# A change to a kernel

A Trainium2 kernel in raw Bass. Each change is traced through the code before it is run; then its result is given, and at the end why.

## The inputs

From the reference program:

~~~python
D_MODEL = 1024
BATCH = 1
SEQ = 512
DEPTH = 1
MLSTM_HEADS = 4
MLSTM_WIDTH = D_MODEL
MLSTM_VDIM = MLSTM_WIDTH // MLSTM_HEADS
MLSTM_QKDIM = MLSTM_VDIM // 2
MLSTM_CONV = 4
MLSTM_CHUNK = 64
S5_WIDTH = D_MODEL // 2
S5_GROUP = 16
S5_GROUPS = S5_WIDTH // S5_GROUP
S5_STATE = 64
S5_DT_MIN = 1e-3
S5_DT_MAX = 1e-1
FFN_HIDDEN = ((8 * D_MODEL // 3 + 127) // 128) * 128
FFN_CONV = 3
ALPHA = (2.0 * DEPTH) ** 0.25
BETA = (8.0 * DEPTH) ** -0.25
LN_EPS = 1e-5
IN_SIZES = (MLSTM_WIDTH, MLSTM_WIDTH, MLSTM_HEADS, MLSTM_HEADS, S5_WIDTH, D_MODEL, D_MODEL)
IN_WIDTH = sum(IN_SIZES)
IN_SPLITS = tuple(int(s) for s in np.cumsum(IN_SIZES)[:-1])
F_OFF = 2 * MLSTM_WIDTH + MLSTM_HEADS
_first_inputs = first_inputs
_narrow_inputs = first_inputs
D_MIX = D_MODEL
ATT_HEADS = 8
HEAD_DIM = 64
D_ATT = ATT_HEADS * HEAD_DIM
D_CONV = D_MIX - D_ATT
DILATED_PATTERNS = ((128, 1), (512, 4), (2048, 16))
ROPE_THETA = 500000.0
ROT_DIM = HEAD_DIM // 4
CONV_WIDTH = 31
def setup_inputs(seed=0):
    out = dict(first_inputs(seed))
    for name, value in second_inputs(seed + 1).items():
        if name != "x":
            out[name + "_2"] = value
    return out
def setup_inputs(seed=0):
    import zlib
    import numpy as np
    out = dict(_drawn_inputs(seed))
    spreads = {}
    factors = {'mem_2': 4.172,
     'norm_mix_g_2': 8.0,
     'conv_b_2': 8.0,
     'conv_ln_g_2': 8.0,
     'conv_ln_b_2': 8.0,
     'norm_x_g_2': 8.0,
     'norm_mem_g_2': 8.0,
     'w_xq_2': 4.916,
     'w_xk_2': 4.942,
     'w_xv_2': 3.941,
     'w_xo_2': 3.923,
     'norm_mlp_g_2': 37.452,
     'norm_final_g_2': 7.784}
    for name, (base, spread) in spreads.items():
        noise = np.random.default_rng([zlib.crc32(name.encode()), seed]).standard_normal(out[name].shape)
        drawn = base * np.exp(spread * noise) if base else spread * noise
        out[name] = __import__('jax').numpy.asarray(drawn.astype(out[name].dtype))
    for name, factor in factors.items():
        out[name] = (out[name] * factor).astype(out[name].dtype)
    return out
~~~

## The kernel

This version passes the check below. Parts that the changes do not touch are left out, as marked.

~~~python
import concourse.bass as bass
from concourse import mybir
from contextlib import ExitStack
import math
import numpy as np
F32 = mybir.dt.float32
F32R = mybir.dt.float32r
ALU = mybir.AluOpType
ACT = mybir.ActivationFunctionType
AX = mybir.AxisListType
P = 128
S = 512
TT = S // P
D = 1024
KD = D // P
# ... lines 16 to 20 left out
S5G = 16
S5P = 64
# ... lines 23 to 28 stand in the diff
OFF_XM, OFF_OM, OFF_GATE = 0, D, 2 * D
OFF_US = OFF_GATE + 2 * H1
OFF_GA = OFF_US + S5W
OFF_GB = OFF_GA + D
H2 = 8
HD2 = 64
DA = H2 * HD2
AT = DA // P
CW = 31
HALO = (CW - 1) // 2
NMEM = 256
MT = NMEM // P
XH = 4
XD = D // XH
DFF = 4 * D
UT = DFF // P
EPS = 1e-6
# ... lines 46 to 60 left out
class Queue:
    def __init__(self, engine, sem):
        self.engine, self.sem, self.count, self.waited = engine, sem, 0, {}
    def wait(self, *marks):
        for m in marks:
            if m is None:
                continue
            if isinstance(m, list):
                self.wait(*m)
                continue
            sem, value = m
            if self.waited.get(id(sem), 0) < value:
                self.waited[id(sem)] = value
                self.engine.wait_ge(sem, value)
    def do(self, make, *marks):
        self.wait(*marks)
        self.count += 1
        make(self.engine).then_inc(self.sem, 1)
        return (self.sem, self.count)
    def step(self, make, *marks):
        return self.do(make, (self.sem, self.count) if self.count else None, *marks)
    def quiet(self, make, *marks):
        self.wait(*marks)
        make(self.engine)
    def dma(self, make, sem, *marks):
        self.wait(*marks)
        sem[1] += 16
        make(self.engine).then_inc(sem[0], 16)
        return (sem[0], sem[1])
    def now(self):
        return (self.sem, self.count) if self.count else None
class Core:
    def __init__(self, nc, ctx):
        self.nc, self.ctx = nc, ctx
# ... lines 95 to 97 left out
        self.pool = Queue(nc.gpsimd, self.sem("pool_done"))
        self.sync = Queue(nc.sync, self.sem("sync_done"))
        self.bank = [ctx.enter_context(nc.psum_tensor(f"bank{i}", [P, 512], F32)) for i in range(8)]
        self.bank_free = [None] * 8
        self.acc_turn = 0
        self.acc = [0, 1, 2, 3]
        self.misc_turn = 0
# ... lines 105 to 112 stand in the diff
    def next_misc(self):
        self.misc_turn = (self.misc_turn + 1) % len(self.misc)
        return self.misc[self.misc_turn]
def build(nc, io, out):
    with ExitStack() as ctx:
# ... lines 118 to 120 left out
        bank, bank_free = k.bank, k.bank_free
        x_tok = k.sb("x_tok", [P, TT, D])
        h_hi = k.sb("h_hi", [P, KD, S], F32R)
        h_lo = k.sb("h_lo", [P, KD, S], F32R)
# ... lines 125 to 132 left out
        NSCR = 3
        scr = k.sb("scr", [P, NSCR, 512])
        half = k.sb("half", [P, 4, KD])
        mod = k.sb("mod", [P, 4 * KD])
        stats = k.sb("stats", [P, 16, 6])
        mv = k.sb("mv", [P, 16, 2])
        sm = k.sb("sm", [P, 8, 16])
        aeT = k.sb("aeT", [P, TT, 36])
        grow = k.sb("grow", [P, D])[:, :]
        def part(buf, at, *shape):
            n = 1
            for s_ in shape:
                n *= s_
            v = buf[:, at:at + n]
            if len(shape) == 2:
                return v.rearrange("p (a b) -> p a b", a=shape[0])
            if len(shape) == 3:
                return v.rearrange("p (a b c) -> p a b c", a=shape[0], b=shape[1])
            return v
        def col(name, i=0, n=1, p0=0, p1=P):
            at = COL_AT[name] + i
            return cols[p0:p1, at:at + n]
        const_sem = [k.sem("const_loaded"), 0]
        x_sem = [k.sem("x_loaded"), 0]
        side_sem = [k.sem("side_loaded"), 0]
        act.dma(lambda e: e.dma_start(x_tok[:, :, :], io["x"][0].rearrange("(t p) d -> p t d", p=P)), x_sem)
        x_loaded = (x_sem[0], x_sem[1])
        act.dma(lambda e: e.dma_start(cols[:, :], io["cols"]), const_sem)
        act.dma(lambda e: e.dma_start(ident[:, :], io["ident"]), const_sem)
        act.dma(lambda e: e.dma_start(causal[:, :], io["causal"]), const_sem)
# ... lines 163 to 171 left out
        def load(parts):
# ... lines 173 to 175 left out
            for src, (a, b) in parts:
                v = raw[:, i, at:at + a * b].rearrange("p (a b) -> p a b", a=a)
                mark = sync.dma(lambda e: e.dma_start(v, src), raw_sem[i], raw_free[i])
# ... lines 179 to 181 left out
        class Block:
            def __init__(self, parts, body):
                self.parts, self.body, self.next, self.slot, self.over = parts, body, None, None, False
            def fetch(self):
                if self.slot is not None:
                    return
                _, i, mark, n = load(self.parts)
# ... lines 189 to 195 left out
            def run(self):
# ... lines 197 to 207 left out
                pe.wait(self.ready)
# ... lines 209 to 211 left out
        def chain(*lists):
            every = [b for l in lists for b in l]
# ... lines 214 to 222 stand in the diff
                if i < n - 1:
                    pe.quiet(f)
            return pe.do(f)
        def both(hi, lo):
            def at(i, t=None):
                s_ = slice(0, hi.shape[2]) if t is None else slice(t * P, (t + 1) * P)
                return hi[:, i, s_], lo[:, i, s_]
            return at
        def w_cols(w, kt, c, n=P):
            return w[0:kt * P, c:c + n].rearrange("(k p) c -> p k c", p=P), (kt, n)
        def feature_blocks(w, c0, ncols, kt, acts, ready, n, consume):
            def make(m):
# ... lines 235 to 257 stand in the diff
                                pe.quiet(lambda e: e.matmul(ps, ah, wv[0][:, i, :], start=first, stop=False))
                                pe.quiet(lambda e: e.matmul(ps, ah, wv[1][:, i, :], start=False, stop=False))
                                f = lambda e: e.matmul(ps, al, wv[0][:, i, :], start=False, stop=final)
                                if i < gn - 1:
# ... lines 262 to 270 stand in the diff
            pe.wait(bank_free[b], const_loaded, marks)
            for i, s_ in enumerate(srcs):
                f = lambda e, i=i, s_=s_: e.transpose(bank[b][0:s_.shape[1], i * P:i * P + s_.shape[0]], s_,
                                                      ident[0:s_.shape[0], 0:s_.shape[0]])
                if i < len(srcs) - 1:
                    pe.quiet(f)
            done = pe.do(f)
            return b, done
# ... lines 279 to 285 left out
        def row_stats(xs, width, marks, at=0, halves=(0, 1)):
            nb = (width + 511) // 512
            w_ = width // nb
            for t, xt in enumerate(xs):
                for j in range(nb):
                    if j in halves:
                        dve.do(lambda e: e.bn_stats(stats[:, (at + t) * nb + j, :], xt[:, j * w_:(j + 1) * w_]), marks)
            for t in range(len(xs)):
                m = dve.step(lambda e: e.bn_aggr(mv[:, at + t, :], stats[:, (at + t) * nb:(at + t + 1) * nb, :].rearrange("p a b -> p (a b)")))
            return m
        def row_scale(n, eps, rms, at, row):
            mean, var = mv[:, at:at + n, 0], mv[:, at:at + n, 1]
            v, y, t_ = (sm[:, row + i, at:at + n] for i in range(3))
            if rms:
                dve.step(lambda e: e.tensor_tensor(t_, mean, mean, ALU.mult))
                m = dve.step(lambda e: e.scalar_tensor_tensor(v, t_, eps, var, ALU.add, ALU.add))
            else:
                m = dve.step(lambda e: e.tensor_scalar(v, var, eps, None, ALU.add))
            return inv_sqrt(v, y, t_, m)
        def normalise(xs, outs, width, eps, rms, marks, at=0, row=0, by_act=False):
# ... lines 306 to 321 left out
        scr_free = [None] * NSCR
# ... lines 323 to 327 left out
        def split_scaled(src, hi, lo, scale, *marks):
            m = act.do(lambda e: e.activation(hi, src, ACT.Copy, scale=scale), *marks)
            return dve.do(lambda e: e.scalar_tensor_tensor(lo, src, scale, hi.bitcast(F32), ALU.mult, ALU.subtract), m, *marks)
        def turn_scaled(xn, marks, dst, scale, bias, tiles=TT, nf=KD, func=ACT.Identity, f0=0):
# ... lines 332 to 357 left out
            def step(kk):
                src = io["w_ada"][0, kk * P:(kk + 1) * P, part_ * D:(part_ + 1) * D].rearrange("(k p) c -> p k c", p=P)
                (wv,), slot, mark, _ = load([(src, (1, D))])
                if kk == 0:
                    m = dve.step(lambda e: e.tensor_scalar(acc, wv[:, 0, :], c_act[:, kk:kk + 1], None, ALU.mult), mark, c_ready)
                else:
                    m = dve.step(lambda e: e.scalar_tensor_tensor(acc, wv[:, 0, :], c_act[:, kk:kk + 1], acc, ALU.mult, ALU.add), mark)
                raw_free[slot] = m
                if kk == KD - 1:
                    last(m)
            return [lambda kk=kk: step(kk) for kk in range(KD)]
        def ada_cols(part_, at, plus1, ready):
            def last(m):
                b = k.next_misc()
                pe.wait(bank_free[b], m, ones_set)
# ... lines 373 to 394 left out
        def side():
            return (side_sem[0], side_sem[1])
        def load_rows(dst, src, *marks):
            act.dma(lambda e: e.dma_start(dst, src.partition_broadcast(P)), side_sem, *marks)
# ... lines 399 to 406 left out
        xn = part(s5a, 6912, TT, D)
        marks = normalise([x_tok[:, t, :] for t in range(TT)], [xn[:, t, :] for t in range(TT)], D, LN_EPS, False, x_loaded, by_act=True)
        mod1 = []
        for step in ada_cols(0, 0, 0.0, mod1) + ada_cols(1, KD, 1.0, mod1):
            step()
        act.wait(mod1)
        dve.wait(mod1)
        h_ready = turn_scaled(xn, marks, (h_hi, h_lo), lambda f: mod[:, KD + f:KD + f + 1], lambda f: mod[:, f:f + 1])
        xn_free = pe.now()
        h_at = both(h_hi, h_lo)
        w_in = io["w_in"][0]
        def project(name, c0, ncols, dst):
            marks = [None] * (ncols // P)
            def consume(m, ps, done):
                marks[m] = act.do(lambda e: e.activation(dst[:, m, :], ps, ACT.Identity, bias=col(name, m)), done)
                return marks[m]
# ... lines 423 to 436 left out
        gb_done, s5_over, ys_ready, branch_done = {}, [], [], []
        gb_blocks = feature_blocks(w_in, OFF_GB, D, KD, h_at, h_ready, S, gb_tile)
        def glu_block(m_):
# ... lines 440 to 450 stand in the diff
                bank_free[bg] = m
                tg = act.do(lambda e: e.activation(branch[:, m_, :], branch[:, m_, :], ACT.Tanh), gb_done[m_])
# ... lines 453 to 457 left out
        branch_blocks = [glu_block(m_) for m_ in range(KD)]
        chain(us_blocks, xm_blocks, gb_blocks, gate_block, branch_blocks)
        for b_ in us_blocks:
# ... lines 461 to 474 left out
        for i, nm in enumerate(("s5_b_re", "s5_b_im")):
            act.dma(lambda e, i=i, nm=nm: e.dma_start((b_re, b_im)[i], io[nm][0].rearrange("g p c -> (g p) c").rearrange("(j p) c -> p j c", p=P)), side_sem)
        for i, nm in enumerate(("s5_c_re", "s5_c_im")):
            for d_ in range(2):
                act.dma(lambda e, i=i, nm=nm, d_=d_: e.dma_start(c_nat[i][:, :, d_, :], io[nm][0].rearrange("g c p -> (g c) p").rearrange("(j p) s -> p j s", p=P)), side_sem)
        act.dma(lambda e: e.dma_start(iota, io["iota"]), side_sem)
# ... lines 481 to 547 left out
        dve.wait(b_turned, pads, xn_free, c_turned)
        act.wait(s5_loaded)
        Y5 = 3
        k.acc = [0, 1, 2]
# ... lines 552 to 580 left out
        def s5_out(j, n5, n6):
# ... lines 582 to 585 left out
            pe.wait(c_turned, n5, bank_free[Y5] if q == 0 else None)
# ... lines 587 to 629 left out
        k.acc = [0, 1, 2, 3]
# ... lines 631 to 633 left out
        for q_ in (act, dve, pool):
            q_.wait(s5_over)
# ... lines 636 to 640 left out
        rows = k.sb("rows", [P, 6, S], F32, heads)
        rows8, sel = rows[:, 2, :], rows[:, 4, :]
        ys_at = both(ys_hi, ys_lo)
# ... lines 644 to 649 left out
        moved = act.dma(lambda e: e.dma_start(rows[hi, 2, :], rows8[H1:2 * H1, :]), move_sem, act.now())
# ... lines 651 to 674 left out
        act.dma(lambda e: e.dma_start(sel[0:H1, :], io["sel"]), side_sem, negA)
# ... lines 676 to 688 left out
        bt, done = transpose4([rows[0:36, 0, t * P:(t + 1) * P] for t in range(TT)], [floor_ready, negA])
# ... lines 690 to 696 left out
        for h in range(H1):
            (wq, wk), slot, mark, _ = load([(w_[h].rearrange("(k p) c -> p k c", p=P), (2, DK)) for w_ in wqk])
            for n_, (wv_, dst) in enumerate(((wq, q_all), (wk, k_all))):
                b = k.next_misc()
                pe.wait(mark, xc_marks[2 * h], xc_marks[2 * h + 1], bank_free[b])
# ... lines 702 to 713 left out
        k.misc = [5, 6, 7]
        hm_marks = []
        s_of, w_of = {}, {}
        def head_weights(h):
# ... lines 718 to 723 left out
            act.wait(m, aeT_ready)
# ... lines 725 to 743 left out
        def head_values(h):
            W = WS[h % 2]
            for i in range(TT):
                b = k.next_misc()
                pe.wait(bank_free[b], s_of[h][i], v_marks)
# ... lines 749 to 759 left out
        def head_norm(h):
# ... lines 761 to 772 left out
            dve.wait(m, hm_marks)
# ... lines 774 to 787 left out
        k.misc = [4, 5, 6, 7]
        fill(len(fillers))
        free_now = lambda: [pe.now(), dve.now(), act.now(), pool.now()]
        heads.close()
# ... lines 792 to 801 stand in the diff
        brow, gain_row, bias_row = (part(rows_m, D * i, D) for i in range(3))
# ... lines 803 to 805 left out
        rows1 = side()
# ... lines 807 to 817 left out
        om_blocks = feature_blocks(w_in, OFF_OM, D, KD, h_at, h_ready, S, gate_heads)
        y_marks, ga_of = [], {}
# ... lines 820 to 823 left out
        def ya_tile(m_, ps, done):
# ... lines 825 to 829 left out
            y_marks.append(m)
# ... lines 831 to 840 stand in the diff
                r = dve.do(lambda e: e.tensor_tensor(sv, ps, grow[:, s_], ALU.mult), done, g_ready, scr_free[i])
# ... lines 842 to 847 left out
                    return r
# ... lines 849 to 889 stand in the diff
        tmp_f = k.sb("tmp_f", [P, TT * D], F32, ffn)
        brow, gain_row, bias_row = (part(rows_f, D * i, D) for i in range(3))
        load_rows(brow, io["b_ada"][0, 5 * D:6 * D])
# ... lines 893 to 903 stand in the diff
        pool.quiet(lambda e: e.memset(gp[0][:, 0:2], 0.0))
        z0 = pool.do(lambda e: e.memset(gp[1][:, 0:2], 0.0))
        gate_done, gp_free, cv_free = {}, [None, None], [None, None]
        def ffn_gate(m_, ps, done):
            i = m_ % 2
            m = act.do(lambda e: e.activation(gp[i][:, 2:S + 2], ps, ACT.Copy), done, gp_free[i], z0)
            w_ = lambda j: col("fconv_w", j * FT + m_)
            dve.do(lambda e: e.tensor_scalar(cv[i], gp[i][:, 0:S], w_(0), col("fconv_b", m_), ALU.mult, ALU.add), m, cv_free[i])
            dve.step(lambda e: e.scalar_tensor_tensor(cv[i], gp[i][:, 1:S + 1], w_(1), cv[i], ALU.mult, ALU.add))
            m2 = dve.step(lambda e: e.scalar_tensor_tensor(cv[i], gp[i][:, 2:S + 2], w_(2), cv[i], ALU.mult, ALU.add))
            gp_free[i] = m2
            gate_done[m_] = act.do(lambda e: e.activation(cv[i], cv[i], ACT.Gelu_apprx_tanh), m2)
            return m
        f_marks = {0: [], 1: []}
        act_free = [[], []]
        def ffn_val(m_, ps, done):
            i = m_ % 2
            half_, f = divmod(m_, FH)
            r = dve.do(lambda e: e.tensor_tensor(cv[i], cv[i], ps, ALU.mult), done, gate_done[m_])
            m = split_scaled(cv[i], act_hi[:, f, :], act_lo[:, f, :], 1.0, r, act_free[half_])
# ... lines 924 to 988 stand in the diff
                m = act.do(lambda e: e.activation(v2[:, t, :], ps, ACT.Copy), done)
# ... lines 990 to 1000 left out
            dve.do(lambda e: e.tensor_tensor(rt[:, 3], x1, sn, ALU.mult))
# ... lines 1002 to 1009 stand in the diff
            i, sv = take_scr()
            sgm[m_] = (i, sv, act.do(lambda e: e.activation(sv, ps, ACT.Sigmoid), done, scr_free[i]))
# ... lines 1012 to 1018 left out
        g_t = feature_blocks(w_in2, 3 * DA + DA, DA, KD, h_at, h_ready, S, conv_gate)
        v_t = feature_blocks(w_in2, 3 * DA, DA, KD, h_at, h_ready, S, conv_val)
        glu_blocks = [b_ for m_ in range(AT) for b_ in (g_t[m_], v_t[m_])]
        chain(qkv_blocks, glu_blocks)
        for b_ in qkv_blocks + glu_blocks:
# ... lines 1024 to 1038 stand in the diff
            if j == 0:
                act.do(lambda e: e.activation(cacc[:, f, :], x, ACT.Identity, bias=col("conv_b", f), scale=w_), u_marks[f], zu)
# ... lines 1041 to 1055 left out
        den2_ = [sm[:, 2 + i, 0:TT] for i in range(2)]
        rd2 = sm[:, 4, 0:TT]
        pT_free = pe.now()
# ... lines 1059 to 1116 stand in the diff
            bank_free[b] = m
            ct_marks.append(m)
        cs = [c_tok[:, t, :] for t in range(TT)]
        m = normalise(cs, cs, DA, EPS, False, ct_marks)
# ... lines 1121 to 1127 stand in the diff
                if not last:
                    return r
                dve.step(lambda e: e.bn_stats(stats[:, 2 * t + c, :], x_tok[:, t, s_]))
# ... lines 1131 to 1136 stand in the diff
                    if finish:
                        finish(u, sm[:, 5, u:u + 1], m)
                    else:
# ... lines 1140 to 1155 stand in the diff
        xps = [xps_t[:, i] for i in range(2)]
        xpT = k.sb("xpT", [P, MT, S], F32, cross)
        xo_hi = k.sb("xo_hi", [P, KD, S], F32R, cross)
        xo_lo = k.sb("xo_lo", [P, KD, S], F32R, cross)
        xn = k.sb("xn_x", [P, TT, D], F32, cross)[:, :, :]
        xq_marks = []
        def put_xq(m_, ps, done):
            xq_marks.append(act.do(lambda e: e.activation(xqT[:, m_, :], ps, ACT.Copy), done))
            return xq_marks[-1]
        xo_marks = []
        pT_free = pe.now()
        p_free = [pe.now(), pe.now()]
        pm_of = {}
        def x_scores(h):
            xp, mx, den2 = xps[h % 2], mx2[h % 2], den2_[h % 2]
            pm = []
            for t in range(TT):
                b = k.next_misc()
                pe.wait(bank_free[b], xq_marks[2 * h:2 * h + 2], xk_marks)
# ... lines 1175 to 1185 left out
        def x_values(h, pT_free):
            xp, den2 = xps[h % 2], den2_[h % 2]
            m = dve.step(lambda e: e.reciprocal(rd2, den2), pm_of[h])
            pn = [dve.do(lambda e: e.tensor_scalar(xp[:, t, :], xp[:, t, :], rd2[:, t:t + 1], None, ALU.mult), m) for t in range(TT)]
            tm = []
# ... lines 1191 to 1196 left out
            for i in range(2):
                b = k.next_misc()
                pe.wait(bank_free[b], tm, xv_marks)
# ... lines 1200 to 1203 left out
                done = pe.do(f)
                m = split_scaled(bank[b][:, :], xo_hi[:, 2 * h + i, :], xo_lo[:, 2 * h + i, :], 1.0, done)
# ... lines 1206 to 1214 stand in the diff
        for h in range(XH):
            for b_ in xq_blocks[2 * h + 4:2 * h + 6]:
                b_.run()
            if h + 1 < XH:
                x_scores(h + 1)
# ... lines 1220 to 1228 stand in the diff
        mlp = ExitStack()
        UH = UT // 2
# ... lines 1231 to 1238 left out
        def put_u(m_, ps, done):
            half_, f = divmod(m_, UH)
            i = m_ % 2
            rl, sq = rel[:, 2 * i, :], rel[:, 2 * i + 1, :]
            m1 = act.do(lambda e: e.activation(rl, ps, ACT.Relu), done, rel_free[i])
            m2 = dve.do(lambda e: e.tensor_tensor(sq, rl, rl, ALU.mult), m1)
            m3 = act.do(lambda e: e.activation(u_hi[:, f, :], sq, ACT.Copy), m2, u_free[half_])
            m4 = dve.do(lambda e: e.tensor_tensor(u_lo[:, f, :], sq, u_hi[:, f, :].bitcast(F32), ALU.subtract), m3)
# ... lines 1247 to 1253 stand in the diff
            sync.dma(lambda e: e.dma_start(out[0, t * P:(t + 1) * P, :], x_tok[:, t, :]), out_sem, m)
        u_at = both(u_hi, u_lo)
        down1, _ = residual(io["w_down_2"][0], 0, UH, u_at, u_ready[0], None, last=False)
        down2, _ = residual(io["w_down_2"][0], UH * P, UH, u_at, u_ready[1], None, finish)
        chain(up[:UH], down1, up[UH:], down2)
        for b_ in up[:UH] + down1:
            b_.run()
        u_free[1].append(pe.now())
        for b_ in up[UH:] + down2:
            b_.run()
        sync.wait((out_sem[0], out_sem[1]))
# ... lines 1265 to 1268 left out
def _constants():
# ... lines 1270 to 1282 left out
    band = np.ascontiguousarray(bias.reshape(TT, P, S).transpose(1, 0, 2))
# ... lines 1284 to 1287 left out
    rope = np.ascontiguousarray(np.tile(cs, (1, 1, H2)).reshape(2, TT, P, H2 * 8).transpose(2, 0, 1, 3))
# ... lines 1289 to 1321 left out
    arrays, io = {}, {}
# ... lines 1323 to 1325 left out
        io[n] = nc.dram_tensor(f"in_{n}", v.shape, _mybir.dt.from_np(v.dtype), kind="ExternalInput").ap()
# ... lines 1327 to 1330 left out
~~~

## The check

Each version is built for the chip and then run in the instruction-level simulator with its race detector on. The run must end, and the outputs must be finite and agree with the reference within bounds. A version can fail by a data race, a semaphore race, a deadlock, NaN or inf, wrong values, a read of memory that it has not written, or a refusal by the build. The simulator fills memory that was never written with NaN and refuses most reads of bytes that still belong to an earlier tile.

## Change 1, to the kernel above

~~~diff
--- before.py
+++ after.py
@@ -23,6 +23,7 @@
 NST = (S5W // S5G) * S5P // P
 FFH = ((8 * D // 3 + 127) // 128) * 128
 FT = FFH // P
+FH = FT // 2
 FCONV = 3
 ALPHA = 2.0 ** 0.25
 LN_EPS = 1e-5
@@ -105,8 +106,8 @@
         self.misc = [4, 5, 6, 7]
     def sem(self, name):
         return self.ctx.enter_context(self.nc.semaphore(name))
-    def sb(self, name, shape, dt=F32, scope=None):
-        return (scope or self.ctx).enter_context(self.nc.sbuf_tensor(name, shape, dt))
+    def sb(self, name, shape, dt=F32, scope=None, side=None):
+        return (scope or self.ctx).enter_context(self.nc.sbuf_tensor(name, shape, dt, side=side))
     def next_acc(self):
         self.acc_turn = (self.acc_turn + 1) % len(self.acc)
         return self.acc[self.acc_turn]
@@ -214,9 +215,11 @@
             for b, n in zip(every, every[1:]):
                 b.next = n
             return every
-        def product(ps, terms):
+        def product(ps, terms, ready):
             n = len(terms)
+            assert len(ready) == n
             for i, ((lh, ll), (rh, rl)) in enumerate(terms):
+                pe.wait(ready[i])
                 pe.quiet(lambda e: e.matmul(ps, lh, rh, start=(i == 0), stop=False))
                 pe.quiet(lambda e: e.matmul(ps, lh, rl, start=False, stop=False))
                 f = lambda e: e.matmul(ps, ll, rh, start=False, stop=(i == n - 1))
@@ -235,23 +238,23 @@
                 def body(wv):
                     b = k.next_acc()
                     ps = bank[b][:, 0:n]
-                    pe.wait(ready, bank_free[b])
-                    done = product(ps, [((wv[0][:, i, :], wv[1][:, i, :]), acts(i)) for i in range(kt)])
+                    pe.wait(bank_free[b])
+                    done = product(ps, [((wv[0][:, i, :], wv[1][:, i, :]), acts(i)) for i in range(kt)], ready)
                     bank_free[b] = consume(m, ps, done)
                 return Block([w_cols(w, kt, c0 + m * P)], body)
             return [make(m) for m in range(ncols // P)]
-        def token_blocks(w, r0, ncols, kt, acts, ready, consume, tiles=TT, c0=0):
+        def token_blocks(w, r0, ncols, kt, acts, ready, consume, banks=(0, 1, 2, 3)):
             blocks = []
             for c in range(ncols // 512):
                 for g in range(0, kt, 2):
                     gn = min(2, kt - g)
                     def body(wv, c=c, g=g, gn=gn):
-                        if g == 0:
-                            pe.wait([bank_free[t] for t in range(tiles)])
-                        pe.wait(ready)
+                        pe.wait(ready[g:g + gn])
                         last = g + gn == kt
-                        for t in range(tiles):
-                            ps = bank[t][:, :]
+                        for t, b in enumerate(banks):
+                            if g == 0:
+                                pe.wait(bank_free[b])
+                            ps = bank[b][:, :]
                             for i in range(gn):
                                 ah, al = acts(g + i, t)
                                 first, final = g + i == 0, g + i == kt - 1
@@ -262,9 +265,9 @@
                                     pe.quiet(f)
                             done = pe.do(f)
                             if last:
-                                bank_free[t] = consume(c, t, ps, done)
+                                bank_free[b] = consume(c, t, ps, done)
                     rows = slice(r0 + g * P, r0 + (g + gn) * P)
-                    blocks.append(Block([(w[rows, c0 + c * 512:c0 + (c + 1) * 512].rearrange("(k p) c -> p k c", p=P), (gn, 512))], body))
+                    blocks.append(Block([(w[rows, c * 512:(c + 1) * 512].rearrange("(k p) c -> p k c", p=P), (gn, 512))], body))
             return blocks
         def transpose4(srcs, marks, width=P):
             b = k.next_misc()
@@ -440,11 +443,10 @@
             kt = S5W // P
             def body(gate, val):
                 out_ = []
-                pe.wait(ys_ready)
                 for wv in (gate, val):
                     b = k.next_acc()
                     pe.wait(bank_free[b])
-                    out_.append((b, product(bank[b][:, :], [((wv[0][:, i, :], wv[1][:, i, :]), ys_at(i)) for i in range(kt)])))
+                    out_.append((b, product(bank[b][:, :], [((wv[0][:, i, :], wv[1][:, i, :]), ys_at(i)) for i in range(kt)], ys_ready)))
                 (bg, dg), (bv, dv) = out_
                 i, sv = take_scr()
                 m = act.do(lambda e: e.activation(sv, bank[bg][:, :], ACT.Tanh, scale=0.5), dg, scr_free[i])
@@ -792,10 +794,11 @@
         usys_scope.close()
         gated = ExitStack()
         rows_m = k.sb("rows_m", [P, 3 * D], F32, gated)
-        g_hi = k.sb("g_hi", [P, KD, S], F32R, gated)
-        g_lo = k.sb("g_lo", [P, KD, S], F32R, gated)
         y_hi = k.sb("y_hi", [P, KD, S], F32R, gated)
         y_lo = k.sb("y_lo", [P, KD, S], F32R, gated)
+        down_scope = ExitStack()
+        g_hi = k.sb("g_hi", [P, KD, S], F32R, down_scope)
+        g_lo = k.sb("g_lo", [P, KD, S], F32R, down_scope)
         heads_over = free_now()
         act.wait(heads_over)
         dve.wait(heads_over)
@@ -831,10 +834,16 @@
             return r
         ga_blocks = feature_blocks(w_in, OFF_GA, D, KD, h_at, h_ready, S, ga_tile)
         ya_blocks = feature_blocks(io["w_mlstm_down"][0], 0, D, KD, both(g_hi, g_lo), hm_ready, S, ya_tile)
-        def post_norm(w, r0, kt, acts, ready, g_ready, xn, eps, rms, rows, row_ready, first=True, last=True):
+        def run_all(blocks, steps=None):
+            for b_ in blocks:
+                b_.run()
+                if steps:
+                    steps.pop(0)()
+            while steps:
+                steps.pop(0)()
+        def post_norm(w, r0, kt, acts, ready, g_ready, xn, eps, rms, rows, row_ready, later, first=True, last=True):
             marks = []
             gain_row, bias_row = rows
-            xn_free = free_now()
             def consume(c, t, ps, done):
                 s_ = slice(c * 512, (c + 1) * 512)
                 i, sv = take_scr()
@@ -849,41 +858,79 @@
                 dve.step(lambda e: e.bn_stats(stats[:, 2 * t + c, :], x_tok[:, t, s_]))
                 if c == 0 or t % 2 == 0:
                     return r
-                at = t - 1
-                row_stats([x_tok[:, u, :] for u in (at, t)], D, None, at, halves=())
-                m = row_scale(2, LN_EPS, False, at, 0)
-                for u in (at, t):
-                    m = dve.do(lambda e: e.scalar_tensor_tensor(x_tok[:, u, :], x_tok[:, u, :], mv[:, u, 0:1], gain_row, ALU.subtract, ALU.mult), m, row_ready)
-                for u in (at, t):
-                    dve.do(lambda e: e.scalar_tensor_tensor(x_tok[:, u, :], x_tok[:, u, :], sm[:, 1, u:u + 1], bias_row, ALU.mult, ALU.add), m)
-                act.wait(xn_free)
-                marks.extend(normalise([x_tok[:, u, :] for u in (at, t)], [xn[:, u, :] for u in (at, t)], D, eps, rms, dve.now(), at=at, row=4, by_act=True))
+                pair = (t - 1, t)
+                def outer():
+                    row_stats([x_tok[:, u, :] for u in pair], D, None, pair[0], halves=())
+                    m = row_scale(2, LN_EPS, False, pair[0], 0)
+                    for u in pair:
+                        m = dve.do(lambda e: e.scalar_tensor_tensor(x_tok[:, u, :], x_tok[:, u, :], mv[:, u, 0:1], gain_row, ALU.subtract, ALU.mult), m, row_ready)
+                    for u in pair:
+                        dve.do(lambda e: e.scalar_tensor_tensor(x_tok[:, u, :], x_tok[:, u, :], sm[:, 1, u:u + 1], bias_row, ALU.mult, ALU.add), m)
+                def inner():
+                    act.wait(free_now())
+                    marks.extend(normalise([x_tok[:, u, :] for u in pair], [xn[:, u, :] for u in pair], D, eps, rms, dve.now(), at=pair[0], row=4, by_act=True))
+                later.extend([outer, inner])
+                if t < TT - 1:
+                    later.pop(0)()
                 return r
             return token_blocks(w, r0, D, kt, acts, ready, consume), marks
         g1_ready = []
         xn = branch[:, :, :].rearrange("p a b -> p (a b)").rearrange("p (t d) -> p t d", t=TT)
-        mix_blocks, xn_ready = post_norm(io["w_mix_out"][0], 0, KD, both(y_hi, y_lo), y_marks, g1_ready, xn, LN_EPS, False, (gain_row, bias_row), rows1)
-        chain(branch_blocks, om_blocks, [b_ for m_ in range(KD) for b_ in (ga_blocks[m_], ya_blocks[m_])], mix_blocks)
+        later = []
+        mix_blocks, xn_ready = post_norm(io["w_mix_out"][0], 0, KD, both(y_hi, y_lo), y_marks, g1_ready, xn, LN_EPS, False, (gain_row, bias_row), rows1, later)
+        mn_ready, xk_marks, xv_marks = [], [], []
+        def put_xk(m_, ps, done):
+            xk_marks.append(act.do(lambda e: e.activation(xkT[:, m_, :], ps, ACT.Copy), done))
+            return xk_marks[-1]
+        def put_xv(c, t, ps, done):
+            xv_marks.append(act.do(lambda e: e.activation(xv[:, t, c * 512:(c + 1) * 512], ps, ACT.Copy), done))
+            return xv_marks[-1]
+        mn_at = lambda i, t=None: both(mn_hi, mn_lo)(i, t)
+        xk_blocks = feature_blocks(io["w_xk_2"][0], 0, D, KD, mn_at, mn_ready, NMEM, put_xk)
+        xv_blocks = token_blocks(io["w_xv_2"][0], 0, D, KD, mn_at, mn_ready, put_xv, banks=(4, 5))
+        w_up = io["w_ffn_up"][0]
+        h_ready = []
+        g_t = feature_blocks(w_up, FFH, FFH, KD, h_at, h_ready, S, lambda *a: ffn_gate(*a))
+        v_t = feature_blocks(w_up, 0, FFH, KD, h_at, h_ready, S, lambda *a: ffn_val(*a))
+        up = [b_ for m_ in range(FT) for b_ in (g_t[m_], v_t[m_])]
+        down_blocks = [b_ for m_ in range(KD) for b_ in (ga_blocks[m_], ya_blocks[m_])]
+        chain(branch_blocks, om_blocks, down_blocks, mix_blocks, xk_blocks, up)
         mod2 = []
         steps = ada_cols(3, 2 * KD, 0.0, mod2) + ada_cols(4, 3 * KD, 1.0, mod2) + ada_rows(2, brow, g1_ready)
-        for b_ in om_blocks + [b_ for pair in zip(ga_blocks, ya_blocks) for b_ in pair]:
-            b_.run()
-            steps.pop(0)()
-        for b_ in mix_blocks:
-            b_.run()
+        run_all(om_blocks + down_blocks, steps)
+        down_scope.close()
+        down_over = free_now()
+        for q_ in (act, dve):
+            q_.wait(down_over)
+        cross_keys, mem_scope, tok_scope = ExitStack(), ExitStack(), ExitStack()
+        xkT = k.sb("xkT", [P, KD, NMEM], F32, cross_keys, side="right")
+        mn_hi = k.sb("mn_hi", [P, KD, NMEM], F32R, mem_scope, side="right")
+        mn_lo = k.sb("mn_lo", [P, KD, NMEM], F32R, mem_scope, side="right")
+        mem_tok = k.sb("mem_tok", [P, MT, D], F32, tok_scope, side="right")
+        act.dma(lambda e: e.dma_start(mem_tok[:, :, :], io["mem_2"][0].rearrange("(t p) d -> p t d", p=P)), side_sem)
+        mem_loaded = side()
+        mem_norm = []
+        def norm_mem():
+            ms = [mem_tok[:, t, :] for t in range(MT)]
+            mem_norm.extend(normalise(ms, ms, D, EPS, True, mem_loaded))
+        def turn_mem():
+            mn_ready.extend(turn_scaled(mem_tok, mem_norm, (mn_hi, mn_lo), lambda f: col("g_mem", f), None, tiles=MT))
+        run_all(mix_blocks[:4], [norm_mem, lambda: None, turn_mem])
+        run_all(mix_blocks[4:])
+        k.acc = [4, 5, 6, 7]
+        run_all(xk_blocks, later)
+        k.acc = [0, 1, 2, 3]
         act.wait(mod2)
-        h_ready = turn_scaled(xn, xn_ready, (h_hi, h_lo), lambda f: mod[:, 3 * KD + f:3 * KD + f + 1], lambda f: mod[:, 2 * KD + f:2 * KD + f + 1])
+        h_ready.extend(turn_scaled(xn, xn_ready, (h_hi, h_lo), lambda f: mod[:, 3 * KD + f:3 * KD + f + 1], lambda f: mod[:, 2 * KD + f:2 * KD + f + 1]))
         gated.close()
         mixer.close()
+        tok_scope.close()
         mixer_over = free_now()
         for q_ in (act, dve, pool):
             q_.wait(mixer_over)
         second = ExitStack()
-        xkv = k.sb("xkv", [P, 2 * MT * D], F32, second)
+        xv = k.sb("xv", [P, MT, D], F32, second)
         ffn = ExitStack()
-        FH = FT // 2
-        mn_hi = k.sb("mn_hi", [P, KD, NMEM], F32R, ffn)
-        mn_lo = k.sb("mn_lo", [P, KD, NMEM], F32R, ffn)
         act_hi = k.sb("act_hi", [P, FH, S], F32R, ffn)
         act_lo = k.sb("act_lo", [P, FH, S], F32R, ffn)
         rows_f = k.sb("rows_f", [P, 3 * D], F32, ffn)
@@ -893,11 +940,6 @@
         load_rows(gain_row, io["ln2_gain"][0])
         load_rows(bias_row, io["ln2_bias"][0])
         rows2 = side()
-        mem_tok = part(tmp_f, 2048, MT, D)
-        xkT = part(xkv, 0, KD, NMEM)
-        xv = part(xkv, KD * NMEM, MT, D)
-        act.dma(lambda e: e.dma_start(mem_tok, io["mem_2"][0].rearrange("(t p) d -> p t d", p=P)), side_sem)
-        mem_loaded = side()
         gp = [part(tmp_f, 1020 * i, S + 2) for i in range(2)]
         cv_t = k.sb("cv_t", [P, 2, S], F32, ffn)
         cv = [cv_t[:, i, :] for i in range(2)]
@@ -924,65 +966,49 @@
             cv_free[i] = m
             f_marks[half_].append(m)
             return r
-        w_up = io["w_ffn_up"][0]
-        g_t = feature_blocks(w_up, FFH, FFH, KD, h_at, h_ready, S, ffn_gate)
-        v_t = feature_blocks(w_up, 0, FFH, KD, h_at, h_ready, S, ffn_val)
-        up = [b_ for m_ in range(FT) for b_ in (g_t[m_], v_t[m_])]
         g2_ready = []
         xn = part(tmp_f, 0, TT, D)
         w_dn = io["w_ffn_down"][0]
         act_at = both(act_hi, act_lo)
-        dn = []
-        dn.append(post_norm(w_dn, 0, FH, act_at, f_marks[0], g2_ready, xn, EPS, True, (gain_row, bias_row), rows2, last=False)[0])
-        mn_ready, xk_marks, xv_marks = [], [], []
-        def put_xk(m_, ps, done):
-            xk_marks.append(act.do(lambda e: e.activation(xkT[:, m_, :], ps, ACT.Copy), done))
-            return xk_marks[-1]
-        def put_xv(c, t, ps, done):
-            xv_marks.append(act.do(lambda e: e.activation(xv[:, t, c * 512:(c + 1) * 512], ps, ACT.Copy), done))
-            return xv_marks[-1]
-        xk_blocks = feature_blocks(io["w_xk_2"][0], 0, D, KD, both(mn_hi, mn_lo), mn_ready, NMEM, put_xk)
-        xv_blocks = token_blocks(io["w_xv_2"][0], 0, D, KD, both(mn_hi, mn_lo), mn_ready, put_xv, tiles=MT)
-        chain(up[:2 * FH], dn[0], up[2 * FH:])
+        later = []
+        down1, _ = post_norm(w_dn, 0, FH, act_at, f_marks[0], g2_ready, xn, EPS, True, (gain_row, bias_row), rows2, later, last=False)
+        down2, xn_ready = post_norm(w_dn, FH * P, FH, act_at, f_marks[1], g2_ready, xn, EPS, True, (gain_row, bias_row), rows2, later, first=False)
+        h_ready = []
+        w_in2 = io["w_in_2"][0]
+        qkv_blocks = token_blocks(w_in2, 0, 3 * DA, KD, h_at, h_ready, lambda *a: qkv(*a))
+        chain(up[:2 * FH], down1, up[2 * FH:], down2, xv_blocks, qkv_blocks)
         steps = ada_rows(5, brow, g2_ready)
-        for n_, b_ in enumerate(up[:2 * FH] + dn[0]):
-            b_.run()
-            if n_ == 1:
-                ms = [mem_tok[:, t, :] for t in range(MT)]
-                m = normalise(ms, ms, D, EPS, True, mem_loaded)
-                mn_ready.extend(turn_scaled(mem_tok, m, (mn_hi, mn_lo), lambda f: col("g_mem", f), None, tiles=MT))
-            if n_ >= 10 and steps:
-                steps.pop(0)()
+        run_all(up[:FH])
+        run_all(up[FH:2 * FH], steps)
+        run_all(down1)
         act_free[1].append(pe.now())
-        for b_ in up[2 * FH:-1]:
-            b_.run()
-        blocks, xn_ready = post_norm(w_dn, FH * P, FH, act_at, f_marks[1], g2_ready, xn, EPS, True, (gain_row, bias_row), rows2, first=False)
-        chain([up[-1]], blocks, xk_blocks, xv_blocks)
-        for b_ in [up[-1]] + blocks + xk_blocks + xv_blocks:
-            b_.run()
-        h_ready = turn_scaled(xn, xn_ready, (h_hi, h_lo), lambda f: col("g_mix", f), None)
+        run_all(up[2 * FH:] + down2)
+        run_all(xv_blocks, later)
+        h_ready.extend(turn_scaled(xn, xn_ready, (h_hi, h_lo), lambda f: col("g_mix", f), None))
+        mem_scope.close()
         ffn.close()
         ffn_over = free_now()
         for q_ in (act, dve, pool):
             q_.wait(ffn_over)
         att = ExitStack()
-        aa = k.sb("att_area", [P, 22680], F32, att)
+        aa = k.sb("att_area", [P, 23704], F32, att)
         qk_tok = [part(aa, 2048 * i, TT, DA) for i in range(2)]
         v2 = part(aa, 4096, TT, DA)
-        qkT = [part(aa, 6144 + 2048 * i, AT, S) for i in range(2)]
-        rope = part(aa, 10240, 2, TT, H2 * 8)
-        band = part(aa, 10752, TT, S)
-        upad = part(aa, 12800, AT, S + 2 * HALO)
-        cacc = part(aa, 14968, AT, S)
-        probs2 = [part(aa, 17016 + 2048 * i, TT, S) for i in range(2)]
-        rt = part(aa, 21112, 4, H2, 8)
-        ptmp = part(aa, 21368, 2, S)
+        kT = part(aa, 6144, AT, S)
+        qz = [part(aa, 8192 + 2048 * i, AT, S) for i in range(2)]
+        rope = part(aa, 12288, 2, TT, H2 * 8)
+        band = part(aa, 12800, TT, S)
+        upad = part(aa, 14848, AT, S + 2 * HALO)
+        cacc = part(aa, 17016, AT, S)
+        probs2 = [part(aa, 19064 + 2048 * i, TT, S) for i in range(2)]
+        rt = part(aa, 23160, 4, H2, 8)
+        ptmp = scr[:, 0:2, :]
         probT = qk_tok[1]
-        c_tok = qk_tok[0]
+        o_tok = qk_tok[0]
+        c_tok = probs2[0]
         cat = (h_hi, h_lo)
         act.dma(lambda e: e.dma_start(rope, io["rope"]), side_sem)
         act.dma(lambda e: e.dma_start(band, io["band"]), side_sem)
-        w_in2 = io["w_in_2"][0]
         rope_done = []
         def qkv(c, t, ps, done):
             if c == 2:
@@ -1002,8 +1028,9 @@
             dve.step(lambda e: e.tensor_tensor(x1, rt[:, 0], rt[:, 1], ALU.subtract))
             rope_done.append(dve.do(lambda e: e.tensor_tensor(x2, rt[:, 2], rt[:, 3], ALU.add)))
             return m
-        qkv_blocks = token_blocks(w_in2, 0, 3 * DA, KD, h_at, h_ready, qkv)
-        zu = pool.do(lambda e: e.memset(upad[:, :, 0:HALO], 0.0))
+        pool.quiet(lambda e: e.memset(qz[0][64:P, :, :], 0.0))
+        qz_zero = pool.do(lambda e: e.memset(qz[1][0:64, :, :], 0.0))
+        pool.quiet(lambda e: e.memset(upad[:, :, 0:HALO], 0.0))
         zu = pool.do(lambda e: e.memset(upad[:, :, HALO + S:S + 2 * HALO], 0.0))
         sgm, sg_free, u_marks = {}, [None, None], []
         def conv_gate(m_, ps, done):
@@ -1024,15 +1051,20 @@
             b_.run()
         proj_over = pe.now()
         qk_marks = []
+        k.misc = [0, 1, 2, 3, 4, 5, 6, 7]
         for n_ in range(2):
             for f in range(AT):
                 b, done = transpose4([qk_tok[n_][:, t, f * P:(f + 1) * P] for t in range(TT)], rope_done)
-                m = act.do(lambda e, n_=n_, f=f, b=b: e.activation(qkT[n_][:, f, :], bank[b][:, :], ACT.Copy), done)
+                if n_ == 0:
+                    for i, hs in enumerate((slice(0, 64), slice(64, P))):
+                        m = act.do(lambda e: e.activation(qz[i][hs, f, :], bank[b][hs, :], ACT.Copy), done, qz_zero)
+                else:
+                    m = act.do(lambda e: e.activation(kT[:, f, :], bank[b][:, :], ACT.Copy), done)
                 bank_free[b] = m
                 qk_marks.append(m)
         taps, side_taps = [], []
         prod = [ptmp[:, i, :] for i in range(2)]
-        prod_free = [None, None]
+        prod_free = [scr_free[0], scr_free[1]]
         def side_tap(f, j):
             i = j % 2
             x, w_ = upad[:, f, j:j + S], col("conv_w", j * AT + f)
@@ -1059,58 +1091,60 @@
         p_free = [pe.now(), pe.now()]
         pm_of = {}
         def att_scores(h):
-            p0 = 64 * (h % 2)
             probs, mx, den2 = probs2[h % 2], mx2[h % 2], den2_[h % 2]
             pm = []
             for i in range(TT):
                 b = k.next_misc()
-                done = pe.do(lambda e: e.matmul(bank[b][:, :], qkT[0][p0:p0 + 64, h // 2, i * P:(i + 1) * P], qkT[1][p0:p0 + 64, h // 2, :], start=True, stop=True),
+                done = pe.do(lambda e: e.matmul(bank[b][:, :], qz[h % 2][:, h // 2, i * P:(i + 1) * P], kT[:, h // 2, :], start=True, stop=True),
                              bank_free[b], qk_marks)
                 m = dve.do(lambda e: e.tensor_tensor_reduce(probs[:, i, :], bank[b][:, :], band[:, i, :], 1.0, NEG, ALU.add, ALU.max, mx[:, i:i + 1]), done, side(), p_free[h % 2], pm_of.get(h - 2))
                 bank_free[b] = m
                 m = dve.step(lambda e: e.tensor_scalar(mx[:, i:i + 1], mx[:, i:i + 1], -HD2 ** -0.5, None, ALU.mult))
                 pm.append(act.do(lambda e: e.activation(probs[:, i, :], probs[:, i, :], ACT.Exp, bias=mx[:, i:i + 1], scale=HD2 ** -0.5, accum_out=den2[:, i:i + 1]), m))
             pm_of[h] = pm
-        def att_values(h, pT_free):
-            p0 = 64 * (h % 2)
-            probs, den2 = probs2[h % 2], den2_[h % 2]
-            m = dve.step(lambda e: e.reciprocal(rd2, den2), pm_of[h])
-            pn = []
-            for i in range(TT):
-                pn.append(dve.do(lambda e: e.tensor_scalar(probs[:, i, :], probs[:, i, :], rd2[:, i:i + 1], None, ALU.mult), m))
-            tm = []
+        def att_turn(h, pT_free):
+            probs, tm = probs2[h % 2], []
             for j in range(TT):
-                b, done = transpose4([probs[:, i, j * P:(j + 1) * P] for i in range(TT)], pn)
+                b, done = transpose4([probs[:, i, j * P:(j + 1) * P] for i in range(TT)], pm_of[h])
                 m = act.do(lambda e: e.activation(probT[:, j, :], bank[b][:, :], ACT.Copy), done, pT_free)
                 bank_free[b] = m
                 tm.append(m)
             p_free[h % 2] = pe.now()
+            return tm
+        def att_values(h, tm):
             b = k.next_misc()
-            pe.wait(bank_free[b], rope_done)
-            for j in range(TT):
-                f = lambda e: e.matmul(bank[b][p0:p0 + 64, :], v2[:, j, h * 64:(h + 1) * 64], probT[:, j, :], start=(j == 0), stop=(j == TT - 1))
-                if j < TT - 1:
-                    pe.quiet(f, tm[j])
-            done = pe.do(f, tm[TT - 1])
-            ph = slice(p0, p0 + 64)
-            m = split_scaled(bank[b][ph, :], cat[0][ph, h // 2, :], cat[1][ph, h // 2, :], 1.0, done, proj_over)
+            pe.wait(bank_free[b], rope_done, tm)
+            for t in range(TT):
+                for j in range(TT):
+                    f = lambda e: e.matmul(bank[b][:, t * 64:(t + 1) * 64], probT[:, j, t * P:(t + 1) * P], v2[:, j, h * 64:(h + 1) * 64], start=(j == 0), stop=(j == TT - 1))
+                    if (t, j) != (TT - 1, TT - 1):
+                        pe.quiet(f)
+            done = pe.do(f)
+            dve.step(lambda e: e.reciprocal(rd2, den2_[h % 2]), pm_of[h])
+            m = dve.step(lambda e: e.tensor_tensor(o_tok[:, :, h * 64:(h + 1) * 64], bank[b][:, 0:TT * 64].rearrange("p (t c) -> p t c", t=TT), rd2.unsqueeze(2).broadcast_to([P, TT, 64]), ALU.mult), done, qk_tok_free)
             bank_free[b] = m
             return done, m
+        qk_tok_free = pe.now()
         att_scores(0)
         for h in range(H2):
+            tm = att_turn(h, pT_free)
             if h + 1 < H2:
                 att_scores(h + 1)
-            pT_free, m = att_values(h, pT_free)
+            pT_free, o_done = att_values(h, tm)
             for _ in range(2 * CW // H2 + 1):
                 if taps:
                     taps.pop(0)()
                     side_taps.pop(0)()
-        cat_marks = [m]
+        act.wait(proj_over)
+        dve.wait(proj_over)
+        cat_marks = turn_scaled(o_tok, o_done, cat, lambda f: 1.0, None, nf=AT)
         while taps:
             taps.pop(0)()
             side_taps.pop(0)()
         conv_done = [dve.now(), side_acc[0]]
+        scr_free[0], scr_free[1] = prod_free
         ct_marks = []
+        act.wait(p_free)
         for t in range(TT):
             b, done = transpose4([cacc[:, f, t * P:(t + 1) * P] for f in range(AT)], conv_done)
             m = act.do(lambda e, t=t, b=b: e.activation(c_tok[:, t, :], bank[b][:, :], ACT.Copy), done)
@@ -1121,7 +1155,6 @@
         cat_marks.extend(turn_scaled(c_tok, m, cat, lambda f: col("cln_g", f), lambda f: col("cln_b", f), nf=AT, func=ACT.Silu, f0=AT))
         def residual(w, r0, kt, acts, ready, outs, finish=None, last=True):
             marks = []
-            outs_free = free_now()
             def consume(c, t, ps, done):
                 s_ = slice(c * 512, (c + 1) * 512)
                 r = dve.do(lambda e: e.tensor_tensor(x_tok[:, t, s_], x_tok[:, t, s_], ps, ALU.add), done)
@@ -1131,6 +1164,7 @@
                 if c == 0 or t % 2 == 0:
                     return r
                 at = t - 1
+                outs_free = free_now()
                 row_stats([x_tok[:, u, :] for u in (at, t)], D, None, at, halves=())
                 m = row_scale(2, EPS, True, at, 4)
                 for u in (at, t):
@@ -1140,16 +1174,18 @@
                         marks.append(act.do(lambda e: e.activation(outs[:, u, :], x_tok[:, u, :], ACT.Identity, bias=0.0, scale=sm[:, 5, u:u + 1]), m, outs_free))
                 return r
             return token_blocks(w, r0, D, kt, acts, ready, consume), marks
+        h_ready = []
+        xq_blocks = feature_blocks(io["w_xq_2"][0], 0, D, KD, h_at, h_ready, S, lambda *a: put_xq(*a))
         xn = part(aa, 0, TT, D)
         out_blocks, xn_ready = residual(io["w_out_2"][0], 0, KD, both(*cat), cat_marks, xn)
-        chain(out_blocks)
-        for b_ in out_blocks:
-            b_.run()
-        h_ready = turn_scaled(xn, xn_ready, (h_hi, h_lo), lambda f: col("g_x", f), None)
+        chain(out_blocks, xq_blocks)
+        run_all(out_blocks)
+        h_ready.extend(turn_scaled(xn, xn_ready, (h_hi, h_lo), lambda f: col("g_x", f), None))
         att.close()
         att_over = free_now()
         for q_ in (act, dve, pool):
             q_.wait(att_over)
+        k.misc = [4, 5, 6, 7]
         cross = ExitStack()
         xqT = k.sb("xqT", [P, KD, S], F32, cross)
         xps_t = k.sb("xps", [P, 2, TT, NMEM], F32, cross)
@@ -1206,9 +1242,10 @@
                 bank_free[b] = m
                 xo_marks.append(m)
             return done
-        xq_blocks = feature_blocks(io["w_xq_2"][0], 0, D, KD, h_at, h_ready, S, put_xq)
+        h_ready = []
+        up = feature_blocks(io["w_up_2"][0], 0, DFF, KD, h_at, h_ready, S, lambda *a: put_u(*a))
         xo_blocks, xn_ready = residual(io["w_xo_2"][0], 0, KD, both(xo_hi, xo_lo), xo_marks, xn)
-        chain(xq_blocks, xo_blocks)
+        chain(xq_blocks, xo_blocks, up)
         for b_ in xq_blocks[0:4]:
             b_.run()
         x_scores(0)
@@ -1220,9 +1257,10 @@
             pT_free = x_values(h, pT_free)
         for b_ in xo_blocks:
             b_.run()
-        h_ready = turn_scaled(xn, xn_ready, (h_hi, h_lo), lambda f: col("g_mlp", f), None)
+        h_ready.extend(turn_scaled(xn, xn_ready, (h_hi, h_lo), lambda f: col("g_mlp", f), None))
         cross.close()
         second.close()
+        cross_keys.close()
         cross_over = free_now()
         for q_ in (act, dve, pool):
             q_.wait(cross_over)
@@ -1247,7 +1285,6 @@
             rel_free[i] = m4
             u_ready[half_].append(m4)
             return m1
-        up = feature_blocks(io["w_up_2"][0], 0, DFF, KD, h_at, h_ready, S, put_u)
         out_sem = [k.sem("out_stored"), 0]
         def finish(t, scale, m):
             m = dve.do(lambda e: e.scalar_tensor_tensor(x_tok[:, t, :], x_tok[:, t, :], scale, grow, ALU.mult, ALU.mult), m, gfin_ready)
~~~

### Trace

1. Hunks in diff order.
- `FH` moves to module level; `sb` passes `side=`.
- `product`, `feature_blocks` and `glu_block` wait on `ready[i]` per term, with `assert len(ready) == n`.
- `token_blocks` waits on `ready[g:g + gn]` and takes `banks`.
- `g_hi`/`g_lo` move into `down_scope`.
- `post_norm` defers `outer`/`inner` into `later`.
- `xkT`, `mn_hi`, `mn_lo`, `mem_tok` go to the right side; the `mem_2` load on `side_sem` moves earlier; `xk_blocks` use banks 4-7, `xv_blocks` banks 4 and 5.
- `xv` becomes its own tensor; FFN chains are reordered.
- `aa` grows to 23704 and is laid out again; `ptmp` moves to `scr` and `c_tok` to `probs2[0]`; `o_tok`, `kT`, `qz` are new.
- Attention: padded q, `att_turn`, token-major values, `turn_scaled(o_tok, ...)`.
- `residual` takes `outs_free` late; `xq_blocks` and `up` are created earlier; `cross_keys.close()` is added.

2. Does every `ready` list hold one mark per k-tile?
- `f_marks[half_]` gets one append per `ffn_val`: FH = 11 marks for kt = 11. The slices are [0:2] to [10:11].
- `xo_marks` gets index 2h+i, matching `xo_hi[:, 2 * h + i, :]`, 8 marks.
- `u_ready` gets 16 per half for UH = 16.
- `cat_marks = turn_scaled(..., nf=AT)` extended by a second `nf=AT` call gives 4+4 if the helper returns one mark per feature. `h_ready.extend(...)` treats the result as a list.
- The lines that fill `ys_ready` and `hm_ready`, and the body of `turn_scaled`, are left out.

3. Rebinding `h_ready = []`. `feature_blocks` receives the list as an argument, so earlier blocks keep their own list. `om_blocks` and `ga_blocks` were made before the rebinding and hold the first marks. Each new list is extended before its blocks run. `g_t`/`v_t` are rebound only after `up` is built.

4. Allocation order. Left: `g_lo` is the last allocation and `down_scope.close()` frees it before `gated.close()`. Right: `xkT`, `mn_hi`, `mn_lo`, `mem_tok` are opened, then `tok_scope`, `mem_scope`, `cross_keys` are closed, the reverse order. The right side holds 8 KiB each, 32 KiB, against 32 KiB freed by `g_hi` and `g_lo`. The totals cannot be formed from the printed lines. If the right tensors land on the bytes of `g_hi`/`g_lo`, `q_.wait(down_over)` on act and dve precedes the `mem_tok` DMA on act and all first writes.

5. `side_sem`. `rows1 = side()` was taken earlier; the new `mem_tok` DMA adds 16 more. The Trainium skill, "DMA: Bandwidth & Descriptors", states that two DMAs in flight on one semaphore can fill each other's count. Can the wait for `rows1` be met by the `mem_tok` increments? The printed wait `row_ready` = `rows1` sits in `outer`, on dve. Before it, `norm_mem` runs after `mix_blocks[0]` and passes `mem_loaded`, the full count, to `normalise`; `row_stats` does `dve.do(..., marks)`. `Queue.wait` skips a value not above `self.waited`, so dve emits no wait for `rows1` in `outer`. The consumer of `brow` in `ada_rows` (left out) ran among `steps`, ahead of `down_over`, which act waits for before the DMA. `rows2` loads come after `act.wait(mixer_over)`, which covers dve past `mem_loaded`.

6. `later`, mixer. For c = 1: t = 1 leaves [inner01] after running outer01. t = 3 gives [inner01, outer23, inner23], popped after `xk_blocks` 0, 1, 2. inner01 runs `normalise` with `at=0`, so statistics rows (0+t)*2+j = 0..3. Pair 23 keeps rows 4..7 from `bn_stats(stats[:, 2 * t + c, :]`, untouched. `norm_mem` also writes rows 0..3, but it is issued after block 0 of c = 0, while the c = 0 consume comes in block 3, later on dve. `xn_ready` fills as tiles 0, 1, 2, 3. `act.wait(free_now())` orders the writes into `branch` after all prior readers.

7. Banks. `xk_blocks` use 4-7 with `pe.wait(bank_free[b])`, and `put_xk` returns the new mark. `turn_mem` transposes into misc banks 4-7 while the mix groups stay open in 0-3, so no zero region is shared. `xv_blocks` use 4 and 5 with t = 0, 1 matching MT = 2; `xv` is written by act after `mixer_over`. In attention `k.misc` spans 0-7, and every printed user waits on and sets `bank_free[b]`.

8. FFN. `run_all(up[FH:2 * FH], steps)` has 11 blocks. If `ada_rows` returns 8 steps like its `range(KD)` helper, `if steps:` guards the last three. `down1` has `last=False` and adds nothing to `later`. `xn` in `tmp_f` overlaps `gp`; `inner` waits `free_now()`, taken after all of `up`.

9. `aa` layout in elements: `kT` 6144-8192, `qz` 8192-12288, `rope` 512 to 12800, `band` to 14848, `upad` 4×542 = 2168 to 17016, `cacc` to 19064, `probs2` to 23160, `rt` 256 to 23416, within 23704.

10. `qz`. Pool zeroes `qz[0][64:P]` quietly, then `qz[1][0:64]` with `qz_zero`, after pool's `ffn_over` wait. The Trainium skill, "GPSIMD Engine Reference", says an instruction completes when all eight cores are done and each core's queue is in order; this pairing also appears in `z0`. Act copies the other halves after `qz_zero`; the score matmul waits `qk_marks`. All 128 partitions are written, and zeros cancel the other head's rows of `kT`. `kT` is written whole.

11. Values. Four groups share one bank at columns t*64. The Trainium skill, "PSUM — Partial Sum Buffer", says the first matmul of a group clears bits, not data, over the bank. The groups are sequential (t outer, j inner), so a finished sum stays readable. `probT[:, j, t-block]` is [keys, queries], so the output has queries on partitions and `rd2[:, t]` fits. The multiply has one PSUM input and one SBUF input.

12. Hazards in the attention loop.
- `probs` of head h is rewritten by `att_scores(h + 2)` after `p_free[h % 2]`, set in `att_turn(h)`.
- `den2_[h % 2]` is read by the reciprocal of head h. The Exp of h+2 waits a later `dve.step`, which waits all earlier dve work.
- `rd2` is rewritten under `dve.step`.
- `probT` copies wait `pT_free`.
- `o_tok` = `qk_tok[0]` is written after `qk_tok_free`, taken after the q and k transposes.
- `o_done` is the last head's dve step and covers all heads.
- `c_tok` = `probs2[0]` is written after `act.wait(p_free)`.
- `cat` is written after `proj_over` on both act and dve.

13. `ptmp` in `scr`. `prod_free` starts from `scr_free[0]`, `scr_free[1]`, covering the sigmoid slots, and is handed back after the taps. A `take_scr` in `turn_scaled(o_tok, ...)` before the hand-back would be unordered. The loop pops at most 8×8 = 64 taps; the count of `taps` and the helper's body are left out.

14. `residual`. `xn = part(aa, 0, TT, D)` covers `o_tok` and `probT`. `outs_free` is now taken inside `consume`, after the transposes of `o_tok`.

15. Weighing. No printed line gives a fault. The riskiest new access is the write of `o_tok` over the q tokens, closed by `qk_tok_free`; next is the reuse of `scr`, closed by `prod_free`. List lengths and space rest on lines left out. The forecast is a pass, with a build refusal or a data race as the remaining risks.

Verdict before the run: it passes the check (chance of passing: 62 in 100).

### Result

The version failed with a data race.

~~~text
RaceCondition: Serialization hazard (Pool instruction with Q7 core 0 writing SBUF partitions 64-79 then Pool instruction with Q7 core 4 writing SBUF partitions 64-79): the earlier instruction is Pool instruction #243 and engine Pool is only synchronized with Pool instructions through #242 when the current instruction issues; two Q7 cores both reading, or both writing, the same 16 SBUF partitions at the same time can corrupt data and hang the Pool engine (seen on trn2 hardware). Make the Pool engine wait for the earlier instruction's completion before it issues the current one.
Earlier instruction:
I-8313 :  PL Memset wait:S[pool_done]>=236 out=[dt.float32@att_area_set+1525248:[[23704, 64], [1, 2048]]] mode=Const constant=0 
Current instruction:
I-8315 :  PL Memset out=[dt.float32@att_area_set+14848:[[23704, 128], [542, 4], [1, 15]]] mode=Const constant=0 
~~~

## Trying a fix

The message names two Pool memsets. The earlier, #243 (I-8313), starts at 1525248 = 64 × 23704 + 8192, which is `qz[0][64:P, :, :]`. Q7 cores are counted from the operand's start partition, so core 0 writes partitions 64-79 there. The current one, I-8315 at offset 14848, is `upad[:, :, 0:HALO]` over 128 partitions, where core 4 writes 64-79. Core order does not hold two different cores apart. The first memset is `pool.quiet`, without an increment, and neither `qz[1][0:64]` nor `upad` waits, so Pool is synchronized only through #242. The change set this off by adding the memset that starts at 64. A repair must give it an increment and make Pool wait before `upad`. `qz_zero` still orders both halves for act. Other printed memsets, `gp` included, start at partition 0.

~~~diff
--- before.py
+++ after.py
@@ -1029,6 +1029,6 @@
             rope_done.append(dve.do(lambda e: e.tensor_tensor(x2, rt[:, 2], rt[:, 3], ALU.add)))
             return m
-        pool.quiet(lambda e: e.memset(qz[0][64:P, :, :], 0.0))
-        qz_zero = pool.do(lambda e: e.memset(qz[1][0:64, :, :], 0.0))
+        pool.do(lambda e: e.memset(qz[0][64:P, :, :], 0.0))
+        qz_zero = pool.step(lambda e: e.memset(qz[1][0:64, :, :], 0.0))
         pool.quiet(lambda e: e.memset(upad[:, :, 0:HALO], 0.0))
         zu = pool.do(lambda e: e.memset(upad[:, :, HALO + S:S + 2 * HALO], 0.0))
~~~

The `step` makes Pool wait for the count of the `qz[0]` memset, so #243 has completed before `qz[1]` and both `upad` memsets issue. `qz[1][0:64]` and `upad` give partitions 0-63 to the same cores, so they need no further wait. The extra increment is counted by `Queue`, and no tile grows. The remaining risk is a fault later in attention that the first one hid, chiefly in `scr` reuse around `turn_scaled`, whose body is left out. A pass is more likely than not. Chance of passing: 74 in 100.

The patched version passed the check.

The run confirms that the wait before the `upad` memset removes the reported race; the patched version was not run on a chip. The patch cures the fault. It gives up the overlap of the two `qz` memsets, which write different partitions. The code shows another place: mark the first `qz` memset with `do` and let the first `upad` memset wait for that mark. No run tested that place. The try says that a repair must give the first memset an increment and make Pool wait; that is too strict. A memset of `qz[0]` over all 128 partitions would give each partition the core that `upad` gives it, and would need no wait for this hazard; no run tested that either. The padded q layout stays whole.

## Why change 1 failed

The bytes are disjoint. The deciding rule comes from the message: two Q7 cores must not write the same 16 partitions at once. The Trainium skill, "GPSIMD Engine Reference", warns that consecutive Pool instructions are no barrier between cores.

The kernel before the change also had unsynchronised `upad` memsets. Both covered all 128 partitions, so each partition kept one core. The message reports corruption and hangs seen on trn2, so a chip is at risk; not run on a chip.

The trace in hindsight. Step 10 reached the memsets and closed them wrongly: "an instruction completes when all eight cores are done and each core's queue is in order; this pairing also appears in `z0`". It cited the completion rule and skipped the warning on the same page, that completion does not hold back the next Pool instruction. It likened the new memsets to the `z0` pair, but that pair spans all 128 partitions, so its partitions keep their cores.

The step checked only the act and matmul users of `qz`. It did not look at the next Pool neighbour, the `upad` memset. The bodies of `quiet` and `do` show that each waits only on the marks passed to it, and these calls pass none. That no wait stands between them could be read from the printed lines.

Step 15, "No printed line gives a fault", is therefore false, and the forecast of a pass failed with it. The sums of steps 4, 9 and 13 recount correctly. The trace named no second fault, and the patched version showed none.

To carry over. When a change adds or moves a Pool compute instruction, list the Pool compute instructions before and after it that neither a wait on the earlier one's completion nor an explicit drain separates from it. If two of them both read or both write the same 16 SBUF partitions, and their start partitions give those partitions to different cores, expect the race reported here even on disjoint bytes.
